# A change to a kernel

A Trainium2 kernel in Tile. Each change is traced through the code before it is run; then its result is given, and at the end why.

## The inputs

From the reference program:

~~~python
D_MODEL = 1024
BATCH = 1
SEQ = 512
DEPTH = 2
N_MIXERS = 2
N_POOL_LAYERS = (DEPTH + 1) // 2
N_ATTN_LAYERS = DEPTH // 2
ALPHA = (2.0 * DEPTH) ** 0.25
BETA = (8.0 * DEPTH) ** -0.25
LN_EPS = 1e-5
POOL_WINDOWS = (2, 4, 8, 16)
N_GROUPS = len(POOL_WINDOWS)
GROUP_W = D_MODEL // N_GROUPS
HEAD_DIM = 64
N_HEADS = D_MODEL // (2 * HEAD_DIM)
V_DIM = 2 * HEAD_DIM
D_ATTN = N_HEADS * V_DIM
Q_BLOCK = 128
NUM_BUCKETS = 32
MAX_EXACT = NUM_BUCKETS // 2
MAX_DISTANCE = 128
D_FF = ((int(math.ceil(8 * D_MODEL / 3)) + 255) // 256) * 256
kernel_name = "hybrid_pool_diffattn_deepnorm"
_drawn_inputs = setup_inputs
def setup_inputs(seed: int = 0) -> dict:
    key = jax.random.key(seed)
    ks = jax.random.split(key, 20)
    f32 = jnp.float32
    nrm = lambda k, s: jax.random.normal(k, s, f32)
    x = nrm(ks[0], (BATCH, SEQ, D_MODEL))
    pool_w = nrm(ks[1], (N_POOL_LAYERS, N_GROUPS, GROUP_W, GROUP_W)) * (GROUP_W ** -0.5) * BETA
    pool_scale = 1.0 + 0.02 * nrm(ks[2], (N_POOL_LAYERS, D_MODEL))
    w_qk = nrm(ks[3], (N_ATTN_LAYERS, D_MODEL, 2 * D_ATTN)) * (D_MODEL ** -0.5)
    w_v = nrm(ks[4], (N_ATTN_LAYERS, D_MODEL, D_ATTN)) * (D_MODEL ** -0.5) * BETA
    w_qkv = jnp.concatenate([w_qk, w_v], axis=-1)
    w_o = nrm(ks[5], (N_ATTN_LAYERS, D_ATTN, D_MODEL)) * (D_ATTN ** -0.5) * BETA
    lam_p = 0.1 * nrm(ks[6], (N_ATTN_LAYERS, 4, HEAD_DIM))
    subln_g = 1.0 + 0.02 * nrm(ks[7], (N_ATTN_LAYERS, V_DIM))
    rel_table = 0.5 * nrm(ks[8], (NUM_BUCKETS, N_HEADS))
    w_gate = nrm(ks[9], (DEPTH, D_MODEL, D_FF)) * (D_MODEL ** -0.5) * BETA
    w_up = nrm(ks[10], (DEPTH, D_MODEL, D_FF)) * (D_MODEL ** -0.5) * BETA
    w_down = nrm(ks[11], (DEPTH, D_FF, D_MODEL)) * (D_FF ** -0.5) * BETA
    ln_mix_g = 1.0 + 0.02 * nrm(ks[12], (DEPTH, D_MODEL))
    ln_mix_b = 0.02 * nrm(ks[13], (DEPTH, D_MODEL))
    ln_ffn_g = 1.0 + 0.02 * nrm(ks[14], (DEPTH, D_MODEL))
    ln_ffn_b = 0.02 * nrm(ks[15], (DEPTH, D_MODEL))
    return {"x": x, "pool_w": pool_w, "pool_scale": pool_scale, "w_qkv": w_qkv, "w_o": w_o,
            "lam_p": lam_p, "subln_g": subln_g, "rel_table": rel_table, "w_gate": w_gate,
            "w_up": w_up, "w_down": w_down, "ln_mix_g": ln_mix_g, "ln_mix_b": ln_mix_b,
            "ln_ffn_g": ln_ffn_g, "ln_ffn_b": ln_ffn_b}
def setup_inputs(seed=0):
    import zlib
    import numpy as np
    out = dict(_drawn_inputs(seed))
    spreads = {}
    factors = {'pool_scale': 8.0, 'subln_g': 8.0}
    for name, (base, spread) in spreads.items():
        noise = np.random.default_rng([zlib.crc32(name.encode()), seed]).standard_normal(out[name].shape)
        drawn = base * np.exp(spread * noise) if base else spread * noise
        out[name] = __import__('jax').numpy.asarray(drawn.astype(out[name].dtype))
    for name, factor in factors.items():
        out[name] = (out[name] * factor).astype(out[name].dtype)
    return out
~~~

## The kernel

This version passes the check below. Parts that the changes do not touch are left out, as marked.

~~~python
import math
from contextlib import ExitStack
import numpy as np
import concourse.bass as bass
import concourse.tile as tile
from concourse import mybir
from concourse._compat import with_exitstack
from concourse.masks import make_identity
F32 = mybir.dt.float32
F32R = mybir.dt.float32r
BF16 = mybir.dt.bfloat16
AF = mybir.ActivationFunctionType
ALU = mybir.AluOpType
P = 128
S = 512
D = 1024
FF = 2816
DEPTH = 2
KB = D // P
SB = S // P
FB = FF // P
HEADS = 8
HD = 64
WINDOWS = (2, 4, 8, 16)
GW = D // 4
ALPHA = (2.0 * DEPTH) ** 0.25
EPS = 1e-5
LAMBDA_INIT = 0.8 - 0.6 * math.exp(-0.3 * 1)
NUM_BUCKETS = 32
MAX_EXACT = 16
MAX_DISTANCE = 128
MASKED = -1.0e30
LINE = 640
OFF = [0, 128, 384, 768]
AOFF = [896, 256, 640, 0]
AW = 1408
NSC = 1280
WARM = 6
WBUFS = 6
RAWS = 5
HALF = FB // 2
EXTRA = 8
OUTER = ("P1", "Q5", "P6", "Q3", "P2", "P7", "Q4")
DOWN = ("P1", "Q5", "P6", "Q3", "P7", "P2", "Q4")
SPLIT = tuple(tuple(range(k, HALF)) for k in (2, 0))
SPARE = 9
# ... lines 47 to 53 stand in the diff
    nc = tc.nc
    keep = ctx.enter_context(tc.tile_pool(name="keep", bufs=1))
    ps = ctx.enter_context(tc.tile_pool(name="ps", bufs=8, space=bass.MemoryType.PSUM))
    dram = ctx.enter_context(tc.tile_pool(name="dram", bufs=1, space=bass.MemoryType.DRAM))
    def bank(name):
        return ps.tile([P, 512], F32, tag="bank", name=name)
    xt = keep.tile([P, 2, 2, KB, 256], F32R, name="xt")
    def region(name):
        return keep.tile([P, 8192], F32R, tag="region", name=name)
    pooled = region("pooled").rearrange("p (i k t) -> p i k t", i=2, k=KB)
    ph, pl = pooled[:, 0], pooled[:, 1]
    def weight_pair(name):
        return tuple(
            keep.tile([P, 1024], F32R, tag=f"w{q}", name=f"{name}{q}", bufs=WBUFS) for q in "hl"
        )
    first_pair = weight_pair("pw0")
    res = keep.tile([P, SB, D], F32, name="res")
    def load_x(s):
        nc.sync.dma_start(out=res[:, s, :], in_=x[s * P : (s + 1) * P, :])
    parts = {}
    raws = {}
    fetched = [0]
    divided = [0]
    total = wall.shape[0] + EXTRA + SPARE
    shift = []
    sources = {}
    def fetch(upto):
        while fetched[0] < min(upto, total):
            c = fetched[0]
            raw = keep.tile([P, 1024], F32, tag="raw", name=f"raw{c}", bufs=RAWS)
# ... lines 84 to 86 left out
            elif c in sources:
# ... lines 88 to 94 left out
    def split(dst_h, dst_l, src, scale=1.0, low=None):
        if scale != 1.0:
            nc.scalar.mul(dst_h, src, scale)
            nc.vector.scalar_tensor_tensor(
                dst_l, src, scale, dst_h.bitcast(F32), op0=ALU.mult, op1=ALU.subtract
            )
        else:
            nc.scalar.copy(dst_h, src)
            (low or nc.vector).tensor_tensor(dst_l, src, dst_h.bitcast(F32), op=ALU.subtract)
    def cast(upto):
        for c in range(divided[0], min(upto, total)):
            if c not in parts:
# ... lines 107 to 109 left out
                nc.scalar.copy(parts[c][0], raw)
    def ready(upto, low=None):
        while divided[0] < min(upto, total):
# ... lines 113 to 115 left out
            (low or nc.vector).tensor_tensor(l, raws.pop(c), h.bitcast(F32), op=ALU.subtract)
# ... lines 117 to 122 left out
        nc.tensor.matmul(acc, ah, bh, start=start, stop=False)
        nc.tensor.matmul(acc, ah, bl, start=False, stop=False)
        nc.tensor.matmul(acc, al, bh, start=False, stop=stop)
# ... lines 126 to 138 left out
    def load_gb(n, queue=nc.sync):
        gb = keep.tile([P, 2, D], F32, tag="gb", name=f"gb{n}")
        queue.dma_start(out=gb[:, 0, :], in_=lng[n : n + 1, :].broadcast_to([P, D]))
        queue.dma_start(out=gb[:, 1, :], in_=lnb[n : n + 1, :].broadcast_to([P, D]))
        gbs[n] = gb
    def residual(s, d, acc, scale=ALPHA):
        z = res[:, s, d * 512 : (d + 1) * 512]
        nc.vector.scalar_tensor_tensor(z, z, scale, acc, op0=ALU.mult, op1=ALU.add)
    stats = {}
    def stat(n, s, d):
        if (n, s) not in stats:
            stats[n, s] = keep.tile([P, 2, 6], F32, tag="st", name=f"st{n}_{s}", bufs=4)
        nc.vector.bn_stats(stats[n, s][:, d, :], res[:, s, d * 512 : (d + 1) * 512])
    scales = {}
    def spread_of(n, s):
        mv = keep.tile([P, 2], F32, tag="mv", name=f"mv{n}_{s}", bufs=2)
        nc.vector.bn_aggr(mv, stats.pop((n, s)))
        rs = keep.tile([P, 1], F32, tag="rs", name=f"rs{n}_{s}", bufs=2)
# ... lines 157 to 159 left out
        else:
            nc.vector.tensor_scalar(rs, mv[:, 1:2], scalar1=EPS, scalar2=None, op0=ALU.add)
            nc.gpsimd.tensor_tensor(rs, rs, mhalf, op=ALU.pow)
        scales[n, s] = (mv, rs)
    def norm(n, s, done=None):
        if (n, s) not in scales:
            spread_of(n, s)
        mv, rs = scales.pop((n, s))
        z = res[:, s, :]
        if not done:
            nc.vector.tensor_scalar(
                z, z, scalar1=mv[:, 0:1], scalar2=rs, op0=ALU.subtract, op1=ALU.mult
# ... lines 172 to 175 left out
        for c in halves:
            nc.vector.scalar_tensor_tensor(
                z[:, c], z[:, c], mv[:, 0:1], gb[:, 0, c], op0=ALU.subtract, op1=ALU.mult
            )
        for c in halves:
            nc.vector.scalar_tensor_tensor(
                z[:, c], z[:, c], rs, gb[:, 1, c], op0=ALU.mult, op1=ALU.add
            )
            done(s, c)
    def affine(n, s):
        z = res[:, s, :]
        gb = gbs[n]
        nc.vector.tensor_tensor(z, z, gb[:, 0, :], op=ALU.mult)
        nc.vector.tensor_tensor(z, z, gb[:, 1, :], op=ALU.add)
    turns = {}
    def turns_of(n, s):
        turns[n, s] = [bank(f"pt{n}_{s}_{i}") for i in range(2)]
        for kk in range(KB):
            nc.tensor.transpose(
                turns[n, s][kk // 4][:, kk % 4 * P : (kk % 4 + 1) * P],
                res[:, s, kk * P : (kk + 1) * P],
# ... lines 197 to 203 left out
    def turned_half(n, s, i, pt, y=None):
# ... lines 205 to 207 left out
        elif not own:
            y = keep.tile([P, 4, P], F32, tag="y", name=f"y{n}_{s}_{i}", bufs=2)
        for k in range(4):
            kk = 4 * i + k
            src = pt[:, k * P : (k + 1) * P]
            g, b = (t[:, n, kk : kk + 1] for t in (gT, bT))
            if own:
                nc.vector.tensor_scalar(
                    y[:, k, :], src, scalar1=g, scalar2=b, op0=ALU.mult, op1=ALU.add
# ... lines 217 to 223 left out
    def turned(n, s):
        for i, pt in enumerate(turns.pop((n, s))):
# ... lines 226 to 231 left out
    gsum = dram.tile([3, 4, P, 1024], F32, name="gsum")
    second_wall = wall.shape[0] - 3 * FB
    def gate_blocks(k):
        return [wall[second_wall + 4 * k + i] for i in range(4)]
    def gate_piece(k, p):
        b = gate_blocks(k)
        made = {"Q5": 0, "P6": 1, "P7": 2, "Q4": 3}
        return gsum[k, made[p]] if p in made else b[{"P1": 0, "P2": 3, "Q3": 2}[p]]
    def add_in_dram(dst, src):
        for j in range(2):
            c = slice(j * 512, (j + 1) * 512)
            nc.gpsimd.dma_start(out=dst[:, c], in_=src[:, c], accum_op=ALU.add)
    def copy_in_dram(dst, src):
        nc.gpsimd.dma_start(out=dst, in_=src)
    def sums_of(b11, b12, b21, b22, t1, t3, t4, t2):
        for step in (
            ((copy_in_dram, t1, b11), (copy_in_dram, t3, b12)),
            ((add_in_dram, t1, b12), (add_in_dram, t3, b22)),
            ((copy_in_dram, t2, t1),),
            ((add_in_dram, t2, b22),),
            ((copy_in_dram, t4, t2),),
            ((add_in_dram, t4, b21),),
        ):
            for f, dst, src in step:
                f(dst, src)
            yield
    def sums_ahead():
        chains = []
        for k in range(3):
            g11, g12, g22, g21 = gate_blocks(k)
            chains.append(sums_of(g11, g12, g21, g22, *(gsum[k, m] for m in (0, 2, 3, 1))))
# ... lines 263 to 270 stand in the diff
        nc.scalar.preload_act_table_set("silu_and_others")
        scrow = pp.tile([1, D], F32, name="scrow")
        nc.scalar.dma_start(out=scrow, in_=pscale)
        d0 = pp.tile([16, 4, 16], F32, name="d0")
        nc.scalar.dma_start(out=d0, in_=first)
        for c in (slice(0, 512), slice(512, D)):
            nc.sync.dma_start(out=res[:, 1, c], in_=x[P : 2 * P, c])
        load_x(0)
        fetch(1)
        load_x(2)
        fetch(2)
        load_x(3)
        still = pp.tile([P, P], F32, name="still")
        nc.vector.memset(still, 0.0)
        pick = pp.tile([P, P], F32R, name="pick")
        nc.vector.memset(pick.bitcast(F32), 0.0)
        for r in (0, 32):
            nc.vector.memset(pick[r : r + 1].bitcast(F32), 1.0)
        after = pp.tile([P, 144], F32, name="after")
        nc.gpsimd.iota(
            after, pattern=[[1, 144]], base=0, channel_multiplier=-1,
            allow_small_or_imprecise_dtypes=True,
        )
        nc.gpsimd.affine_select(
            out=after, in_=after, pattern=[[1, 144]], compare_op=ALU.is_ge, fill=1024.0,
            base=0, channel_multiplier=-1,
        )
        make_identity(nc, ident)
        srows = pp.tile([P, D], F32R, name="srows")
        for c in range(2):
            nc.gpsimd.memset(srows[:, c * 512 : (c + 1) * 512].bitcast(F32), 0.0)
# ... lines 302 to 317 left out
        for g, w in enumerate(WINDOWS):
            nc.vector.tensor_scalar(
                band[:, g, 0:144], after, scalar1=float(w), scalar2=1.0 / w, op0=ALU.is_lt, op1=ALU.mult
            )
        own = ident.unsqueeze(1).to_broadcast([P, 4, P])
        def split_scale(c):
            cc = slice(c * 512, (c + 1) * 512)
            nc.scalar.copy(srows[0:1, cc], scrow[:, cc])
# ... lines 326 to 329 left out
        nc.scalar.copy(edge, band[:, :, :144])
        split_scale(0)
        split_scale(1)
        nc.scalar.copy(edge[:16, :, 0:16], d0)
        made = {(i, g): bank(f"pool{i}_{g}") for i in range(2) for g in range(4)}
# ... lines 335 to 344 left out
        def scale_weights(c):
            raw = raws[c]
            for j in range(2):
                r = raw[:, j * 512 : (j + 1) * 512].rearrange("p (k e) -> p k e", k=2)
                by = (scale if c else spreads[0])[:, j * GW : (j + 1) * GW]
                nc.vector.tensor_tensor(
                    r, r, by.unsqueeze(1).to_broadcast([P, 2, GW]), op=ALU.mult
                )
        def pool_weights(c, between=lambda: None):
            h, l = weight_pair(f"pw{c}") if c else first_pair
            raw = raws.pop(c)
            cols = [slice(j * 512, (j + 1) * 512) for j in range(2)]
            for cc in cols:
                nc.scalar.copy(h[:, cc], raw[:, cc])
# ... lines 359 to 361 left out
            pw.append((h, l))
# ... lines 363 to 385 left out
        def mixed(s, *ds):
            if s not in mixes:
                mixes[s] = [bank(f"mix{s}_{d}") for d in range(2)]
            acc = mixes[s]
            for g in [2 * d + i for d in ds for i in range(2)]:
                h, l = pw[g // 2]
                o = acc[g // 2][:, (g % 2) * GW : (g % 2 + 1) * GW]
                for k in range(2):
                    kk = 2 * g + k
                    c0 = (g % 2) * 512 + k * GW
                    mm3(
                        o,
                        (ph[:, kk, s * P : (s + 1) * P], pl[:, kk, s * P : (s + 1) * P]),
# ... lines 399 to 411 left out
        nc.scalar.copy(scale, spreads[1])
# ... lines 413 to 425 left out
        nc.scalar.copy(tbh, tb)
        nc.scalar.copy(ohr, oh_)
# ... lines 428 to 438 left out
        nc.scalar.copy(parts[3][0], raws[3])
# ... lines 440 to 454 left out
        nc.scalar.copy(gbT.rearrange("p a n k -> p (a n k)"), pt[:, : lrows.shape[0]])
# ... lines 456 to 460 left out
        pts = [turns.pop((0, i)) for i in range(2)]
        second = pp.tile([P, 4, P], F32, name="second")
        split_turned(0, 0, turned_half(0, 0, 0, pts[0][0]))
        nc.vector.tensor_tensor(
            parts[3][1], raws.pop(3), parts[3][0].bitcast(F32), op=ALU.subtract
# ... lines 466 to 468 left out
        y = turned_half(0, 1, 1, pts[1][1], second)
# ... lines 470 to 482 left out
        line = pp.tile([HEADS, LINE], F32, name="line")
        far = pp.tile([HEADS, 1], F32, name="far")
        nc.scalar.copy(far, b1[:HEADS, P - 1 : P])
# ... lines 486 to 490 left out
    coming = sums_ahead()
    base = [2]
    ROWS = [slice(k, k + n) for k, n in PAIRS]
    def ffn(layer, late):
# ... lines 495 to 498 left out
        early_sums = layer > 0
        c1 = c0 + 2 * FB + SPARE * layer
        w1 = c1 - (EXTRA + SPARE) * layer
        tt = nc.vector.tensor_tensor
        with tc.tile_pool(name=f"ffn{layer}", bufs=1) as fp:
            hid = fp.tile([P, FB, S], F32, name=f"hid{layer}")
# ... lines 505 to 516 left out
            def fetch_item(j):
                p, i = items[j]
                w = 512 * PAIRS[i][1]
                t = keep.tile([P, 1024], F32, tag="raw", name=f"r{layer}_{j}", bufs=RAWS)[:, :w]
                src = {"P1": 0, "P2": 2, "Q3": 3}
                if p in src:
                    nc.sync.dma_start(out=t, in_=block(i, src[p]))
                else:
                    m = {"Q5": 0, "P6": 3, "P7": 1, "Q4": 2}[p]
                    nc.sync.dma_start(out=t, in_=tsum[m, i, :, :w])
                drops[j] = t
            def refill():
                while held[0] < RAWS:
                    if fetched[0] < c1:
                        fetch(fetched[0] + 1)
                    elif fetched_items[0] < len(items):
# ... lines 533 to 537 left out
            chunks, index, place, steps = [], {}, {}, []
            def step(kind, j):
                if kind == "cast" and steps and steps[-1][0] == "low":
                    steps.insert(len(steps) - 1, (kind, j))
                else:
                    steps.append((kind, j))
            def straight(c):
                step("cast", len(chunks))
                step("low", len(chunks))
                chunks.append((c, ()))
            if early_sums:
                for j, w in enumerate(FIRST):
                    place[w] = j
                    straight(c0 + j)
            for k in range(3 if early_sums else 0, HALF):
                j0 = index[k] = len(chunks)
                c = c0 + 4 * k + (SPARE if early_sums else 0)
                if k in split_pairs:
# ... lines 556 to 563 left out
                    ).split(", "):
                        steps.append((w[:-2], j0 + int(w[-1])))
# ... lines 566 to 575 left out
            while steps and steps[0][1] in finished:
                steps.pop(0)
            steps = [w for w in steps if w[1] not in finished]
            def advance(upto, strict=False):
                upto = min(upto, len(chunks))
                while not all(j in finished for j in range(upto)):
                    kind, j = steps.pop(1 if strict and steps[0][1] >= upto else 0)
                    c, pair = chunks[j]
                    refill()
                    t = raws[c]
                    if kind == "sum":
                        tt(t, raws[pair[0]], raws[pair[1]], op=ALU.add)
                    elif kind == "cast":
                        halves[j] = weight_pair(f"g{layer}_{j}")
                        nc.scalar.copy(halves[j][0], t)
                    else:
                        h, l = halves[j]
                        tt(l, t, h.bitcast(F32), op=ALU.subtract)
                        finished.add(j)
                    for d in set((c,) + pair):
                        if uses[d] == (kind, j):
                            raws.pop(d)
                            held[0] -= 1
            def ahead(upto):
                advance(upto)
# ... lines 601 to 612 left out
            def gated(f, pg, pu):
                sg = keep.tile([P, S], F32, tag="y", name=f"sg{layer}_{f}", bufs=2)
                nc.scalar.activation(sg, pg, AF.Silu)
                tt(hid[:, f, :], sg, pu, op=ALU.mult)
            def quarter(a, i, b):
                return xt[:, a, i, 4 * b : 4 * b + 4, :]
            def spare(row):
                return hid[:, row : row + 2, :].rearrange("p r (a t) -> p (r a) t", a=2)
            def sums_of_x():
                def high(m, t):
                    nc.scalar.copy(xs[:, m, 0], t)
                def low(m, t):
                    tt(xs[:, m, 1], t, xs[:, m, 0].bitcast(F32), op=ALU.subtract)
                if early_sums:
                    r0, r1, r2, r3 = (saved[a, i] for a in (1, 0) for i in range(2))
                    saved.clear()
                else:
                    r0, r1, r2, r3 = spare(4), spare(15), spare(6), spare(17)
                    for a, b, t in ((0, 0, r2), (0, 1, r3), (1, 0, r0), (1, 1, r1)):
                        tt(t, quarter(a, 0, b).bitcast(F32), quarter(a, 1, b).bitcast(F32), op=ALU.add)
                        if b:
                            yield
                tt(r1, r0, r1, op=ALU.subtract)
                high(0, r1)
                if early_sums:
                    yield
                    low(0, r1)
                tt(r0, r2, r0, op=ALU.subtract)
                if not early_sums:
                    high(2, r0)
                    yield
                tt(r2, r1, r2, op=ALU.subtract)
                high(1, r2)
                if early_sums:
# ... lines 647 to 649 left out
                yield
                if early_sums:
                    low(1, r2)
                    yield
                tt(r3, r3, r2, op=ALU.add)
                high(3, r3)
                low(2, r0)
                yield
                if not early_sums:
                    low(1, r2)
                    yield
                low(3, r3)
                yield
            terms = {}
            rows_of = hid.rearrange("p (j k) t -> p j k t", j=2)
            def term_slice(k):
                return slice(k % 2 * 512, (k % 2 + 1) * 512)
            def load_terms(k):
# ... lines 668 to 674 left out
                else:
                    t = keep.tile([P, 2, 2, 512], F32, tag="gb", name=f"b{layer}_{k}")
                for j in range(2):
                    nc.gpsimd.dma_start(out=t[:, j], in_=src[:, j])
                nc.gpsimd.dma_start(out=t[:, 0], in_=src[:, :, 1], accum_op=ALU.add)
                terms[k] = t
            def add_terms(k):
# ... lines 682 to 688 left out
                else:
                    t = keep.tile([P, 2, 2, 512], F32, tag="gb", name=f"b{layer}_{k}")
# ... lines 691 to 693 left out
                yield
                q(out=t[:, 0], in_=src[:, :, 1], accum_op=ALU.add)
                q(out=t[:, 1, 0], in_=src[:, 0, 1], accum_op=ALU.add)
                yield
                q(out=t[:, 1, 0], in_=src[:, 1, 1], accum_op=ALU.add)
                yield
# ... lines 700 to 703 left out
                owed.append((dst[2], src[:, 1, 0]))
                yield
            owed = []
            def settle():
                for dst, src in owed:
                    nc.gpsimd.dma_start(out=dst, in_=src, accum_op=ALU.add)
                owed.clear()
            def all_terms():
                for k in range(2 * AHEAD, HALF, 2):
                    for i, _ in enumerate(zip(*(add_terms(k) for k in range(k, min(k + 2, HALF))))):
                        if i == 0:
                            settle()
                        yield
                settle()
            def sum_terms(k):
                t = terms.pop(k)
                tt(t[:, 1, 1], t[:, 0, 0], t[:, 1, 1], op=ALU.add)
                tt(t[:, 1, 0], t[:, 1, 1], t[:, 1, 0], op=ALU.add)
                yield
                dst = tsum[:, k // 2, :, term_slice(k)].rearrange("(j r) p t -> p j r t", j=2)
                for j in range(2):
                    nc.scalar.dma_start(out=dst[:, j], in_=t[:, j])
                if k + 2 < HALF - 1:
                    load_terms(k + 2)
                if k == HALF - 2:
                    load_terms(HALF - 1)
            summed_rows = [0]
            behind = []
            def weight_sums():
                g = sum_terms(summed_rows[0])
                summed_rows[0] += 1
                next(g)
                behind.append(g)
            def sum_hidden(k):
                first, second = hid[:, k, :256], hid[:, k, 256:]
                a12, a22 = hid[:, k + HALF, :256], hid[:, k + HALF, 256:]
                u = fp.tile([P, 2, 256], F32, tag="u", name=f"u{layer}_{k}", bufs=1)
                v = fp.tile([P, 2, 2, 256], F32R, tag="v", name=f"v{layer}_{k}", bufs=2)
                tt(u[:, 0, :], first, second, op=ALU.subtract)
                tt(second, second, a22, op=ALU.subtract)
                tt(u[:, 1, :], a12, first, op=ALU.subtract)
                tt(u[:, 1, :], u[:, 1, :], second, op=ALU.add)
                yield
                nc.scalar.copy(v[:, :, 0, :], u)
                yield
# ... lines 749 to 754 stand in the diff
                        behind.remove(g)
            def split_item(j):
                w = 512 * PAIRS[items[j][1]][1]
                if final and j >= 30 and j % 3 == 2:
                    free = xt[:, j // 3 % 2, j // 6 % 2].rearrange("p k t -> p (k t)")
                    h, l = (free[:, o : o + w] for o in (0, 1024))
                else:
                    h, l = (t[:, :w] for t in weight_pair(f"d{layer}_{j}"))
                split(h, l, drops.pop(j))
                made[j] = (h, l)
            def left(j):
                p, i = items[j]
                r, m = ROWS[i], PAIRS[i][1]
                o = 2 * (j % 2)
                t = xs[:, j // 2 % 4, :, o : o + m, :]
                if p in ("P7", "Q3"):
                    nc.gpsimd.dma_start(out=t.bitcast(F32), in_=ssum[:, 0 if p == "P7" else 1, :, r, :])
                else:
                    q = slice(r.start + HALF, r.stop + HALF)
                    src = {
                        "P1": hid[:, r, :256], "Q5": hid[:, r, 256:], "P6": hid[:, r, :256],
                        "P2": hid[:, q, :256], "Q4": hid[:, q, 256:],
                    }[p]
                    if p == "P6":
                        tt(src, hid[:, r, 256:], src, op=ALU.subtract)
                    split(t[:, 0], t[:, 1], src)
                made[j] += (t[:, 0], t[:, 1])
            def prepare(upto, lefts):
                while prepared[0] < min(upto, len(items)):
                    refill()
                    split_item(prepared[0])
                    held[0] -= 1
                    prepared[0] += 1
                while prepared[1] < min(lefts, len(items)):
                    left(prepared[1])
                    prepared[1] += 1
            def plain(f):
                k = f // 2
                j = index[k] + 2 * (f % 2)
                a = (bank(f"g{layer}_{f}"), bank(f"u{layer}_{f}"))
                for i in range(2):
                    product(a[i], j + i, 0, S)
                    ahead(j + i + 5)
                    next(sums, None)
                    catch_up()
                gated(order[f], *a)
# ... lines 801 to 808 stand in the diff
                    "P2": [quarter(0, i, 1) for i in range(2)],
                    "Q4": [quarter(1, i, 1) for i in range(2)],
                }
                for m, p in enumerate(("Q5", "P6", "P7", "Q3")):
                    lefts[p] = [xs[:, m, i] for i in range(2)]
                rows = hid[:, k : k + HALF + 1 : HALF, :]
                first, second = rows[:, :, :256], rows[:, :, 256:]
                def both(t):
                    return t.rearrange("p (f t) -> p f t", f=2)
                def tile_of(i):
                    if first_pairs and i == 0:
                        return hid[:, (6, 7, 17)[k], :]
                    return keep.tile([P, S], F32, tag="y", name=f"sg{layer}_{k}_{i}", bufs=2)
                def run(p):
                    j = place[k, p]
                    if names[p] not in banks:
                        banks[names[p]] = bank(f"{names[p]}{layer}_{k}")
                    acc = banks[names[p]]
                    h, l = halves[j]
                    xh, xl = lefts[p]
                    for f in range(2):
                        o = acc[:, f * 256 : (f + 1) * 256]
                        for kk in range(4):
                            c = slice((4 * f + kk) * P, (4 * f + kk + 1) * P)
# ... lines 833 to 845 stand in the diff
                    elif p == "Q5":
                        nc.scalar.copy(second, acc)
                    elif p == "P6":
                        nc.scalar.copy(first, acc)
                    elif p == "Q3":
                        tt(first, acc, first, op=ALU.subtract)
                    elif p == "P7":
# ... lines 853 to 879 stand in the diff
                    tt(both(tiles[0]), both(banks["B"]), both(tiles[0]), op=ALU.add)
                def silu():
                    nc.scalar.activation(tiles[0], tiles[0], AF.Silu)
                return run, gate_sum, silu
            early = 6 if early_sums else 3
            sums = sums_of_x()
            if early_sums:
                for i in range(2):
                    saved[1, i] = spare(4 + 11 * i)
                chain = all_terms()
                runs = [strassen(k) for k in range(3)]
                for j, (k, p) in enumerate(FIRST):
                    runs[k][0](p)
                    if j < 2:
                        advance(5 + j, True)
                        late[0, j]()
# ... lines 896 to 908 stand in the diff
                load_terms(1)
                for lo in (0, 256):
                    for f in range(early):
                        for i in range(2):
                            product(accs[f][i], 2 * f + i, lo, lo + 256)
                            if not lo and (f, i) in late:
                                late[f, i]()
                            if not lo and f + i:
                                advance(6, True)
                                next(sums, None)
                        if lo:
                            advance(2 * f + 6)
                            gated(order[f], *accs[f])
                            catch_up()
                            next(sums, None)
                            if f < 2:
                                weight_sums()
                            if f == 1:
                                behind.append(sum_hidden(0))
                plain(early)
            for k in range(3 if early_sums else 2, HALF):
                run, _, _ = strassen(k)
                for p in GATE:
                    run(p)
            load_gb(n - 1)
            while behind:
                catch_up()
            fetched[0] = divided[0] = c1 + FB
            def store(s, c):
                nc.sync.dma_start(out=out[s * P : (s + 1) * P, c], in_=res[:, s, c])
            def add_to(s, d, acc, scale=1.0, op=ALU.add):
                z = res[:, s, d * 512 : (d + 1) * 512]
                nc.vector.scalar_tensor_tensor(z, z, scale, acc, op0=ALU.mult, op1=op)
            def multiply(j, accs, which):
                p, i = items[j]
                wh, wl, h, l = made[j]
                first = p in ("P1", "Q5", "P2") and i == 0
# ... lines 946 to 958 left out
            def gained(s, d):
                c = slice(d * 512, (d + 1) * 512)
                tt(res[:, s, c], res[:, s, c], gbs[n - 1][:, 0, c], op=ALU.mult)
            def shifted(s, d):
                c = slice(d * 512, (d + 1) * 512)
                added = s < 2 or d == 1
                nc.vector.scalar_tensor_tensor(
                    res[:, s, c], gbs[n - 1][:, 1, c], ALPHA if added else 1.0, res[:, s, c],
                    op0=ALU.mult, op1=ALU.add,
                )
            gains = {
                ("P1", 1): [(0, 0)], ("P1", 3): [(1, 0)],
                ("Q5", 0): [(2, 1)], ("Q5", 1): [(3, 1)], ("P6", 3): [(0, 1)], ("P6", 4): [(1, 1)],
                ("P7", 3): [(2, 0)], ("P7", 4): [(3, 0)],
            }
            shifts = {
                ("Q3", 0): [(0, 1)], ("Q3", 1): [(1, 1)], ("Q3", 2): [(2, 1)], ("P7", 0): [(3, 1)],
                ("P7", 1): [(0, 0)], ("P7", 2): [(1, 0)], ("P7", 3): [(2, 0)], ("P7", 4): [(3, 0)],
# ... lines 977 to 980 left out
            for p in DOWN:
                j0 = DOWN.index(p) * len(PAIRS)
                if p in ("P1", "Q5", "P2"):
                    banks[p] = [bank(f"{p}_{layer}_{s}") for s in range(2)]
                accs = banks[{"P1": "P1", "Q5": "Q5", "Q3": "Q5", "P2": "P2"}.get(p, "P1")]
                together = len(PAIRS) - (tail if p == "Q4" else 0)
                for i in range(together):
# ... lines 988 to 990 left out
                    if p == "Q4":
# ... lines 992 to 1007 left out
                if final and p == "P7":
                    load_gb(n, nc.gpsimd)
                for s in range(2):
                    if p == "P1":
                        add_to(s, 0, accs[s], ALPHA)
                    elif p == "Q5":
                        add_to(2 + s, 1, accs[s], ALPHA)
                    elif p == "P6":
                        add_to(s, 1, accs[s], ALPHA, op=ALU.subtract)
                    elif p == "Q3":
                        add_to(s, 1, accs[s])
                        stat(n, s, 1)
                    elif p == "P7":
                        add_to(2 + s, 1, accs[s], op=ALU.subtract)
                        stat(n, 2 + s, 1)
                    elif p == "P2":
                        add_to(s, 0, accs[s])
                        stat(n, s, 0)
                    elif p == "Q4":
# ... lines 1027 to 1037 left out
    def attention(late):
        n = 2
        with tc.tile_pool(name="attn", bufs=1) as ap:
# ... lines 1041 to 1054 left out
            def scalars():
                lj = ap.tile([P, HD], F32, name="lj")
                le = ap.tile([P, 2], F32, name="le")
                for i in range(2):
                    nc.vector.tensor_tensor_reduce(
                        out=lj, in0=lp[:, 2 * i, :], in1=lp[:, 2 * i + 1, :], op0=ALU.mult,
                        op1=ALU.add, scale=1.0, scalar=0.0, accum_out=le[:, i : i + 1],
# ... lines 1062 to 1064 left out
                nc.vector.tensor_scalar(
                    nlam, le[:, 1:2], scalar1=le[:, 0:1], scalar2=-LAMBDA_INIT,
                    op0=ALU.subtract, op1=ALU.add,
                )
                nc.vector.tensor_scalar(
                    gcol, gcol, scalar1=1.0 - LAMBDA_INIT, scalar2=None, op0=ALU.mult
# ... lines 1071 to 1077 left out
            quads = {
                "P1": (0, 0), "Q3": (1, 1), "P2": (1, 0),
            }
            sums = {"Q5": 0, "P6": 1, "P7": 2, "Q4": 3}
# ... lines 1082 to 1084 left out
            def outer_sums(h):
                for m, src, add in (
# ... lines 1087 to 1092 left out
                )[h]:
                    if add:
                        nc.gpsimd.dma_start(out=wsum[m], in_=src, accum_op=ALU.add)
# ... lines 1096 to 1099 left out
            for p in OUTER:
                if p == "P7":
# ... lines 1102 to 1111 left out
            shift.append((c, EXTRA))
            for k, p in FIRST:
                sources[c] = gate_piece(k, p)
                c += 1
            shift.append((c, SPARE))
# ... lines 1117 to 1139 left out
            def values(h):
# ... lines 1141 to 1145 left out
                return vh, vl, started.pop(h)
# ... lines 1147 to 1176 left out
            def start_scores(h):
                soft[h] = [ap.tile([P, NSC], F32, tag=f"p{c}", name=f"p{c}_{h}") for c in range(2)]
# ... lines 1179 to 1182 left out
            def score_block(h, q):
                (qh, ql), (kh, kl) = qk[h, "q"], qk[h, "k"]
                mn, sm, _ = mid[h]
                w = (q + 1) * P
                wide = max(w, 256)
                accs = [bank(f"s{h}_{q}_{c}") for c in range(2)]
# ... lines 1189 to 1195 left out
                for c in range(2):
                    p = soft[h][c][:, OFF[q] : OFF[q] + w]
                    nc.vector.tensor_tensor_reduce(
                        out=p, in0=accs[c][:, :w], in1=biases[h][:, w - 1 :: -1] if w < S else biases[h][:, ::-1],
                        op0=ALU.add, op1=ALU.min, scale=1.0, scalar=3.0e38,
# ... lines 1201 to 1206 left out
            def combine(h, q):
                _, sm, w1 = mid[h]
# ... lines 1209 to 1211 left out
                nc.vector.tensor_scalar(
                    p1[:, r], p1[:, r], scalar1=sm[:, q, 1:2], scalar2=nlam,
                    op0=ALU.mult, op1=ALU.mult,
                )
                nc.vector.scalar_tensor_tensor(
                    p0[:, r], p0[:, r], sm[:, q, 0:1], p1[:, r], op0=ALU.mult, op1=ALU.add
                )
            def transposed(h):
                a = soft.pop(h)[0]
                for nb, ks in enumerate(((0,), (3, 1), (2,))):
                    pt = bank(f"at{h}_{nb}")
                    o = 0
                    for k in ks:
# ... lines 1225 to 1231 left out
                    at = AOFF[ks[0]] + (P if ks[0] == 3 else 0)
# ... lines 1233 to 1263 left out
            def scaled(h, between=lambda: None):
                acc, rs = outs[h]
                full = kept[:, h, :] if h < 3 else rs
                nc.vector.scalar_tensor_tensor(full, acc, gcol, rs, op0=ALU.mult, op1=ALU.mult)
                w = 256 if h < 3 else S
                oh, ol = (slots[h if h < 6 else 16 + h][:, i, :w] for i in range(2))
                nc.scalar.copy(oh, full[:, :w])
# ... lines 1271 to 1275 left out
            def head_sums(j, rs):
                if not ysum:
                    ysum.append(keep.tile([P, 4, 2, 256], F32R, tag="gb", name="ysum"))
                tt = nc.vector.tensor_tensor
                t = keep.tile([P, 2, 256], F32, tag="y", name=f"hs{j}", bufs=2)
                first, second = kept[:, j, :256], kept[:, j, 256:]
                tt(t[:, 0], second, rs[:, 256:], op=ALU.subtract)
                tt(t[:, 1], first, second, op=ALU.subtract)
                tt(first, t[:, 0], first, op=ALU.subtract)
                tt(second, rs[:, :256], first, op=ALU.add)
# ... lines 1286 to 1293 left out
            def left(p, j, s):
                r = slice(s % 2 * P, s % 2 * P + P)
                if p in ("P6", "Q3"):
                    i = 6 * (p == "Q3") + j
                    return tuple(late_sums[:, i + 3 * e, r] for e in range(2))
                if p == "Q5":
                    return tuple(ysum[0][:, j, e, r] for e in range(2))
                if p == "P7":
                    return tuple(slots[j][:, e, 256 + r.start : 256 + r.stop] for e in range(2))
                h = j + (3 if p in ("P2", "Q4") else 0)
                o = 256 if p == "Q4" else 0
# ... lines 1305 to 1311 left out
            def outer(p, s, acc):
                for j in range(3):
                    w = parts[places[p] + j // 2]
                    o = j % 2 * 512
                    gather(
                        acc, left(p, j, s), tuple(t[:, o : o + 512] for t in w),
                        p in ("P1", "Q5", "P2") and j == 0,
# ... lines 1319 to 1328 left out
            for h in range(HEADS):
# ... lines 1330 to 1342 left out
                if h + 1 < HEADS:
                    load_bias(h + 1)
                if 0 < h < 7:
                    outer_sums(h - 1)
                next(coming, None)
                accs = [bank(f"{nm}{h}") for nm in "qk"]
                w = take(2)
                if h == 0:
                    query(accs[0], w[0], 0, 256)
                    late()
                    query(accs[1], w[1], 0, 256)
                ready(where[0] + 1)
                query(accs[0], w[0], 256 if h == 0 else 0, 512)
                split_query(h, "q", accs[0])
                if h > 0:
                    transposed(h - 1)
                query(accs[1], w[1], 256 if h == 0 else 0, 512)
                if h == 0:
                    split_query(h, "k", accs[1])
                    start_values(1, 0)
                ready(where[0] + (5 if h == HEADS - 1 else 2))
                if h > 0:
                    split_query(h, "k", accs[1])
                ready(where[0] + (6 if h == HEADS - 1 else 3))
                if h == HEADS - 1:
                    split_sums(0)
                if h > 0:
                    mix(h - 1)
                next(coming, None)
                start_scores(h)
# ... lines 1373 to 1378 stand in the diff
                combine(h, 2)
            a = [bank(f"woA{s}") for s in range(2)]
            for s in range(2):
                outer("P1", s, a[s])
                z = res[:, s, :512]
                nc.vector.scalar_tensor_tensor(z, z, ALPHA, a[s], op0=ALU.mult, op1=ALU.add)
            combine(HEADS - 1, 3)
            last = HEADS - 1
            def added(s, d, acc, scale=1.0, op=ALU.add):
                z = res[:, s, d * 512 : (d + 1) * 512]
                nc.vector.scalar_tensor_tensor(z, z, scale, acc, op0=ALU.mult, op1=op)
            root(last - 1)
            c = [bank(f"woC{s}") for s in range(2)]
            for s in range(2):
                outer("Q5", s, c[s])
            ready(cw + 7)
            outer("P6", 0, a[0])
            for s in range(2):
                added(2 + s, 1, c[s], ALPHA)
            split_sums(1)
            ready(cw + 8)
            transposed(last)
            outer("P6", 1, a[1])
            scaled(last - 1)
            outer("Q3", 0, c[0])
            ready(cw + 9)
            for s in range(2):
                added(s, 1, a[s], ALPHA, ALU.subtract)
            ready(cw + 10)
            mix(last)
            outer("Q3", 1, c[1])
# ... lines 1410 to 1413 left out
            for s in range(2):
                outer("P2", s, b[s])
# ... lines 1416 to 1430 left out
            outer("P7", 0, a[0])
# ... lines 1432 to 1435 left out
            outer("P7", 1, a[1])
# ... lines 1437 to 1450 left out
            for s in (2, 3):
                outer("Q4", s, a[s - 2])
# ... lines 1453 to 1491 left out
def layout(w):
# ... lines 1493 to 1497 left out
    pieces.append(pw.reshape(2, 2, 2, P, GW).transpose(0, 3, 1, 2, 4).reshape(2, P, 1024))
    def ffn(layer):
        g = cols(w["w_gate"][layer], P)
        u = cols(w["w_up"][layer], P)
        for k in range(HALF):
            f = [k, k + HALF]
            if k in SPLIT[layer]:
                halves = [m[f][:, :, h : h + 4] for m, h in ((g, 0), (u, 0), (u, 4), (g, 4))]
                pieces.append(np.stack(halves).transpose(0, 2, 1, 3, 4).reshape(4, P, 1024))
            else:
                pieces.append(np.stack([g[f], u[f]], 1).reshape(4, P, 1024))
        d = w["w_down"][layer].reshape(2, HALF, P, 2, 512)
        for k, n in PAIRS:
            q = d[:, k : k + n].transpose(0, 3, 2, 1, 4)
            if n == 2:
                pieces.append(q.reshape(4, P, 1024))
            else:
                pieces.append(q.reshape(2, 2, P, 512).transpose(0, 2, 1, 3).reshape(2, P, 1024))
    ffn(0)
    qkv = w["w_qkv"][0]
    q = cols(qkv[:, :D], P).reshape(HEADS, P, 1024)
    k = cols(qkv[:, D : 2 * D], P).reshape(HEADS, P, 1024)
    v = cols(qkv[:, 2 * D :], 256)
    v = v.reshape(4, P, 2, 1024).transpose(0, 2, 1, 3)
    for h in range(HEADS):
        if h % 2 == 0:
            pieces.append(v[h // 2])
        pieces.append(np.stack([q[h], k[h]]))
    pieces.append(w["w_o"][0].reshape(HEADS, P, D))
    ffn(1)
    return np.ascontiguousarray(np.concatenate(pieces, 0))
def kernel(**inputs):
    import concourse.bacc as bacc
    from concourse.bass_utils import run_bass_kernel_spmd
    w = {k: np.asarray(v) for k, v in inputs.items()}
    first, onehot = constants()
    arrays = {
# ... lines 1535 to 1540 left out
        "in_lng": np.ascontiguousarray(
            np.stack([w["ln_mix_g"], w["ln_ffn_g"]], 1).reshape(2 * DEPTH, D)
        ),
        "in_lnb": np.ascontiguousarray(
            np.stack([w["ln_mix_b"], w["ln_ffn_b"]], 1).reshape(2 * DEPTH, D)
# ... lines 1546 to 1552 left out
    args = [
        nc.dram_tensor(n, a.shape, mybir.dt.from_np(a.dtype), kind="ExternalInput").ap()
        for n, a in arrays.items()
    ]
    args.append(nc.dram_tensor("out", (S, D), F32, kind="ExternalOutput").ap())
# ... lines 1558 to 1560 left out
    return r.results[0]["out"].reshape(1, S, D)
~~~

## The check

Each version is built for the chip and then run in the instruction-level simulator with its race detector on. The run must end, and the outputs must be finite and agree with the reference within bounds. A version can fail by a data race, a semaphore race, a deadlock, NaN or inf, wrong values, a read of memory that it has not written, or a refusal by the build. The simulator fills memory that was never written with NaN and refuses most reads of bytes that still belong to an earlier tile. Tile gives a tile its slot at its first write; tiles of one tag take their slots in the order in which the code first writes them, while other ready work may be reordered; a deadlock over slots is found when the kernel is built. The race detector takes semaphore waits and drains, with what follows from them, as order. Queue order serves between TensorE's matmuls and transposes, except in the row-tile case below; on another engine it does not order a compute instruction's write after an earlier compute instruction's read, whatever the distance. It also counts as data races, when nothing orders them, two engines on one PSUM bank and 32-partition quadrant, reads included; two matmuls from different row tiles of one tiling mode into one bank and quadrant; and two Pool instructions in which different Q7 cores both read or both write the same 16 partitions, the cores being counted from each operand's start partition. A wait on an engine's compute instruction covers its earlier compute instructions. Most reads of SBUF or PSUM bytes last written under another tensor's name are refused, padding included.

## Change 1, to the kernel above

~~~diff
--- before.py
+++ after.py
@@ -47,7 +47,8 @@
 AHEAD = 2
 GATE = ("P1", "Q5", "P6", "Q3", "P7", "P2", "Q4")
 FIRST = [(k, p) for k in range(3) for p in ("P1", "P2")]
-FIRST += [(k, p) for p in ("Q5", "P6", "P7", "Q3", "Q4") for k in range(3)]
+FIRST += [(k, "Q4") for k in range(3)]
+FIRST += [(k, p) for ks in ((0, 1), (2,)) for p in ("Q5", "P6", "P7", "Q3") for k in ks]
 PAIRS = [(0, 2), (2, 2), (4, 2), (6, 2), (8, 2), (10, 1)]
 @with_exitstack
 def trunk(ctx, tc, x, wall, pscale, lam_p, subln, table, lng, lnb, first, onehot, out):
@@ -263,8 +264,8 @@
         for i in range(AHEAD):
             c = wall.shape[0] - FB + 4 * i
             chains.append(sums_of(*(wall[c + j] for j in range(4)), *(tsums[1][m, i] for m in range(4))))
-        for group in (chains[:3], chains[3:]):
-            for _ in zip(*group):
+        for i in range(0, len(chains), 2):
+            for _ in zip(*chains[i : i + 2]):
                 yield
     ctx.enter_context(tc.manual_schedule())
     with tc.tile_pool(name="pool", bufs=1) as pp:
@@ -749,6 +750,10 @@
                 tt(v[:, :, 1, :], u, v[:, :, 0, :].bitcast(F32), op=ALU.subtract)
                 yield
                 nc.scalar.dma_start(out=ssum[:, :, :, k, :], in_=v.bitcast(F32))
+            owing = []
+            def in_turn():
+                while owing:
+                    yield from owing.pop(0)
             def catch_up():
                 for g in list(behind):
                     if next(g, g) is g:
@@ -801,8 +806,10 @@
                 if f % 2:
                     behind.append(sum_hidden(k))
             def strassen(k):
-                names = {"P1": "A", "P6": "A", "P7": "A", "Q4": "A", "Q5": "C", "Q3": "C", "P2": "B"}
                 first_pairs = early_sums and k < 3
+                names = {"P1": "A", "P6": "A", "P7": "A", "Q4": "D" if first_pairs else "A", "Q5": "C", "Q3": "C", "P2": "B"}
+                opening = ("P1", "Q5", "P2", "Q4") if first_pairs else ("P1", "Q5", "P2")
+                closing = ("Q4", "Q3", "P2", "P7") if first_pairs else ("Q4", "Q3", "P2")
                 banks, tiles = {}, {}
                 lefts = {
                     "P1": [quarter(0, i, 0) for i in range(2)],
@@ -833,13 +840,14 @@
                             for e, (w, x) in enumerate(((h, xh), (h, xl), (l, xh))):
                                 nc.tensor.matmul(
                                     o, w[:, c], x[:, kk, :],
-                                    start=p in ("P1", "Q5", "P2") and f + kk + e == 0,
-                                    stop=p in ("Q4", "Q3", "P2") and (f, kk, e) == (1, 3, 2),
+                                    start=p in opening and f + kk + e == 0,
+                                    stop=p in closing and (f, kk, e) == (1, 3, 2),
                                     skip_group_check=True,
                                 )
                     acc = both(acc)
                     if first_pairs and p in ("P1", "P2"):
                         return
+                    g1 = None
                     if p == "P1":
                         tiles[0] = tile_of(0)
                         nc.scalar.copy(both(tiles[0]), acc)
@@ -853,27 +861,36 @@
                         tt(second, second, acc, op=ALU.subtract)
                     elif p == "P2":
                         tt(both(tiles[0]), acc, both(tiles[0]), op=ALU.add)
-                    else:
+                    elif not first_pairs:
                         g1 = tile_of(1)
                         nc.scalar.activation(both(g1), acc, AF.Silu)
+                    elif first_pairs:
+                        tiles[1] = hid[:, (18, 8, 19)[k], :]
+                        nc.scalar.copy(both(tiles[1]), acc)
+                    if first_pairs and p == "P7":
+                        g1 = tile_of(1)
+                        tt(both(g1), acc, both(tiles[1]), op=ALU.add)
+                        nc.scalar.activation(g1, g1, AF.Silu)
+                        tt(second, both(g1), second, op=ALU.mult)
                     if j >= early:
                         ahead(j + 6)
                         catch_up()
-                        if early_sums and j > 10:
+                        if early_sums and j > 9:
                             next(chain, None)
                     if not early_sums and k == split_pairs[0] and p == "P1":
                         weight_sums()
                     if p == "P2":
                         nc.scalar.activation(tiles[0], tiles[0], AF.Silu)
-                    elif p == "Q4":
+                    elif p == ("Q3" if first_pairs else "Q4"):
                         tt(first, both(tiles[0]), first, op=ALU.mult)
-                        tt(second, both(g1), second, op=ALU.mult)
+                        if not first_pairs:
+                            tt(second, both(g1), second, op=ALU.mult)
                         if not early_sums and k < HALF - 1:
                             weight_sums()
                         if not first_pairs:
                             behind.append(sum_hidden(k))
-                        elif k == 0:
-                            behind.append(w for i in range(3) for w in sum_hidden(i))
+                        else:
+                            owing.append(sum_hidden(k))
                 def gate_sum():
                     tiles[0] = tile_of(0)
                     nc.scalar.copy(both(tiles[0]), both(banks["A"]))
@@ -896,13 +913,15 @@
                     if j == 1:
                         nc.scalar.preload_act_table_set("silu_and_others")
                     if 2 <= j < early:
-                        advance(j + 3, True)
-                    if j in (3,4,5,8,10):
+                        advance(j + 5, True)
+                    if j in (4,5,6,8,9):
                         next(sums)
-                    if j in (2,4,6):
-                        runs[(2,4,6).index(j)][1]()
-                    if p == "P7":
+                    if j in (3,5,7):
+                        runs[(3,5,7).index(j)][1]()
+                    if p == "P6":
                         runs[k][2]()
+                    if p == "Q3" and k == 1:
+                        behind.append(in_turn())
             else:
                 accs = [(bank(f"g{layer}_{f}"), bank(f"u{layer}_{f}")) for f in range(early)]
                 load_terms(0)
@@ -1373,6 +1392,8 @@
                 score_block(h, 0)
                 score_block(h, 1)
                 combine(h, 0)
+                if h >= 5:
+                    next(coming, None)
                 score_block(h, 2)
                 combine(h, 1)
                 score_block(h, 3)
~~~

### Trace

**1. Hunks, in order.**
- `FIRST`: order of the 21 early gate products of layer 1. This also orders `sources` and the weight slots.
- `sums_ahead`: five DRAM chains in groups of 2, 2, 1 instead of 3, 2.
- `owing`/`in_turn`: a new queue of `sum_hidden` generators (tags `u`, `v`, DRAM `ssum`).
- `strassen`: for first pairs Q4 goes to its own bank "D", with new `opening`/`closing` flag tuples.
- `run`: Q4 is parked in `hid` row 18, 8 or 19; `g1` is formed at P7; `chain` starts at j=10; the `first` product moves to Q3; `owing` is filled at Q3.
- Driver loop: `advance(j + 5)`, `next(sums)` at 4,5,6,8,9, `gate_sum` at 3,5,7, `silu` after P6, `in_turn` pushed after Q3 of k=1.
- Attention: one more `next(coming)` for h >= 5.

**2. The new order.** j=0..5 are P1/P2 for k=0,1,2. j=6,7,8 are Q4 for k=0,1,2. Q5 is 9,10, P6 11,12, P7 13,14 and Q3 15,16 for k=0,1. Then k=2 has Q5 17, P6 18, P7 19, Q3 20. That makes 21 entries, matching 12 stored blocks plus SPARE 9. `place[w] = j` and `sources` both iterate `FIRST`, so they agree.

**3. Are the DRAM sums issued before they are fetched?** Q4 is `gsum[k, 3]`, which is `t4`, written in the sixth and last step of `sums_of`, and Q4 is now the first sum needed. Each chain has six yields, so the groups need 18 calls. Calls per head: one after `outer_sums`, one before `start_scores`, plus one for h=5,6,7, giving 16 + 3 = 19. Calls 1–6 finish chains 0 and 1 (by h=2). Calls 7–12 finish chains 2 and 3 (second call of h=5). Calls 13–18 finish chain 4 (second call of h=7). Chunk c0+6 lies beyond the w_o pieces and only `RAWS = 5` raws are held, so its fetch comes after the last head begins, while the gate chains end at h=5. Program order is right, and Tile waits on the DRAM tiles. The accumulating DMAs of one chain stay in dependent steps over tracked tiles.

**4. Arithmetic for first pairs.** Formerly g1 = silu(A) with A = P1+P6+P7+Q4. Now D = Q4 is copied to `tiles[1]`, and P7 does `tt(both(g1), acc, both(tiles[1]), op=ALU.add)` with acc = P1+P6+P7, then Silu: the same sum. `tt(second, second, acc, op=ALU.subtract)` still runs first in the P7 branch, on the same A. Q3 forms `first = C - first`, then multiplies by `tiles[0]`. That tile was summed by `gate_sum` at j=3,5,7 and passed through Silu after P6 (j=11,12,18), before Q3 at 15,16,20. `gate_sum` reads A before P6 adds to it: k=2 at j=7, P6 at j=18. The second product is issued at P7, after Q5 filled `second`. The values agree.

**5. Flags.** D receives `start` at f+kk+e = 0. As the Trainium skill's PSUM page has it, that clears the bits of the whole bank on the quadrants written, so the f=1 half overwrites and then accumulates. A gets `start` at P1 only, and C at Q5 only. For later pairs and layer 0, `opening` and `closing` equal the old tuples. Operands: one PSUM and one SBUF input on the Vector engine, and ScalarE reading PSUM into fp32 SBUF, are legal.

**6. Do banks run out?** After j=5: A0, A1, A2 and B2 remain, since B0 and B1 are freed by `gate_sum` at 3 and 5. Just before the second of those, six are live. D0 makes five, and each D is freed by its copy. At j=10: A0–A2, C0, C1. C2 comes at 17, after A0 and A1 are done. The peak is below 8. A strict ring would put A2 on A0, but tiles take any free slot: the old order had A2 at j=4 with A0 held until j=18, so the ring reading contradicts a kernel that built.

**7. Weight slots, `WBUFS = 6`.** After run j=2, `advance(7, True)` reaches chunk 6, reusing chunk 0, already read. j=3 reaches chunk 7 (chunk 1), j=5 reaches chunk 9 (chunk 3). After j=6, `ahead(12)` finishes chunk 11 and may cast chunk 12, which needs chunk 6's slot, and run 6's matmuls are already issued. No cycle. The raws of the 21 early products are consumed in fetch order, so five suffice for them.

**8. Are the `xs` sums ready?** Early `sums_of_x` yields five times; calls come at j=4,5,6,8,9. Call 2 (j=5) gives `low(0)`, used by Q5 at 9. Call 3 (j=6) gives `low(1)`, used by P6 at 11. Call 4 (j=8) gives `high(3)` and `low(2)`, used by P7 at 13. Call 5 (j=9) gives `low(3)`, used by Q3 at 15. `high(2)` must be among lines 647–649, inside call 2. Q4 reads `quarter(1, i, 1)` of `xt`, not `xs`. The bare `next(sums)` makes five calls on five yields, so no StopIteration.

**9. The parked rows.** Rows 18, 8, 19 are written at j=6,7,8 and read at 13,14,19. The owners k=7 (7,18) and k=8 (8,19) come much later. `saved[1, i]` holds rows 4,5,15,16, and `tile_of` 6,7,17. The rows staged by `add_terms` stand in lines left out. The only visible hint is the [P,2,2,512] shape and `rows_of`; pairs 9–10 (rows 9,10,20,21) would stay clear, but no printed line shows it. `chain` now starts at j=10, still after the last `next(sums)` at j=9, the same relation as 11 after 10. This remains open but without evidence of overlap.

**10. Could `u`, with one slot, deadlock among generators?** Q3 of k=0 (15) and k=1 (16) fill `owing`, then `in_turn` is pushed. `catch_up` calls: j=17,18,19 run k=0's three steps. j=20 ends k=0 and starts k=1; k=2 is appended just after. Pair 3: P1 and Q5 are k=1's steps 2 and 3; P6 ends k=1 and starts k=2; Q3 and P7 are steps 2 and 3; P2 ends it. `sum_hidden(3)` is pushed only at pair 3's Q4. The `u` tiles never overlap, and `owing` is not empty when k=2's turn comes. Both products of k=0,1,2 precede their sums, so the in-place update of `second` in `sum_hidden` touches finished rows.

**11. Tag `y`.** `g1` for k=0,1,2 is written and read out within its own P7 step, so two slots serve. `g1 = None` is set before every branch, and non-first Q4 still sets it.

**12. Weighing.** No printed line gives a fault. The riskiest new access is the parking of Q4 in `hid` rows 18, 8, 19. It is closed as to owner by `run` for k=7 and 8 coming much later, and as to reading by `tt(both(g1), acc, both(tiles[1]), op=ALU.add)`. A clash with the unseen staging rows would give wrong values. The forecast is a pass.

Verdict before the run: it passes the check (chance of passing: 82 in 100).

### Result

The version passed the check.

## Why change 1 passed

A near version deadlocked:

~~~text
DeadlockException: Deadlock detected!
Tile u1_2_7423 (needed by I-7425, InstTensorTensor from kernel.py::743) is waiting for a slot of tag 'u' of pool 'ffn1' (bufs=1); all of that tag's slots are held by u1_1_7383.
Tile raw137_7499 (needed by I-7500, InstDMACopy from kernel.py::94) is waiting for a slot of tag 'raw' of pool 'keep' (bufs=5); all of that tag's slots are held by raw129_7064, raw133_7217, raw134_7303, raw135_7419, raw136_7461.
If the tiles on a line above must be live at the same time, raise bufs= for their tag or give some of them another tag.
  line 1579, in kernel: with tile.TileContext(nc) as tc:
~~~

From that version to this one:

~~~diff
--- before.py
+++ after.py
@@ -921,5 +921,5 @@
                     if p == "P6":
                         runs[k][2]()
-                    if p == "Q3" and k in (1, 2):
+                    if p == "Q3" and k == 1:
                         behind.append(in_turn())
             else:
~~~

The tightest place is the one-slot tag `u` (`bufs=1` in `sum_hidden`) now that sums are queued in `owing`. `in_turn` drains with `yield from owing.pop(0)`, so one generator finishes each `sum_hidden` before starting the next. The push `if p == "Q3" and k == 1:` makes exactly one.

`catch_up` at j=17, 18, 19 runs pair 0. At j=20 it ends pair 0 and writes u1_1. Pair 2 is appended after that, and the same generator reaches it at pair 3's P6, after u1_1's last read.

The near version pushed for `k in (1, 2)`. At pair 3's P1, the first generator issues only pair 1's `nc.scalar.copy`, while the second pops pair 2 and writes `u1_2`. The last read of u1_1, the `tt(v[:, :, 1, :], u, ...)` step, comes later in program order on the same engine. The message says this: `u1_2` waits for tag 'u', "held by u1_1". The `raw` line is likely a consequence.

The deciding rule comes from the code and the message: under `tc.manual_schedule()`, where both are on the same engine, a one-slot tile must have its last read issued before the next tile's first write. The near deadlock stops the build, so no program reaches a chip.

The trace in hindsight. Step 10 decided it: it traced the generator calls and closed the `u` overlap, the very fault of the near version, though step 12 named the parked rows as riskiest.

Step 6 is false in "Just before the second of those, six are live": A0, A1, B1, A2, B2 make five, so the bank conclusion stands.

Step 3's fetch timing, step 8's "must be among lines 647–649" and step 9's staging rows rested on left-out lines. The pass settles these for the simulator: the sums arrive in time, and rows 18, 8, 19 are not clobbered.

To carry over. When generators that share a one-slot tag are queued, count how many drainers can be live at once, and run them call by call to see that each tile's last read is issued before the next one's first write.
